# A change to a kernel

A Trainium2 kernel in raw Bass. Each change is traced through the code before it is run; then its result is given, and at the end why.

## The inputs

From the reference program:

~~~python
D_MODEL = 2048
BATCH = 1
SEQ = 256
DEPTH = 1
HEAD_DIM = 128
N_HEADS = D_MODEL // HEAD_DIM
MIX_W = N_HEADS * HEAD_DIM
A_HEADS = 3 * N_HEADS // 8
C_HEADS = N_HEADS // 4
B_HEADS = N_HEADS - A_HEADS - C_HEADS
A_W = A_HEADS * HEAD_DIM
B_W = B_HEADS * HEAD_DIM
C_W = C_HEADS * HEAD_DIM
DIL_PATTERNS = ((128, 1), (512, 4), (2048, 16))
BAND_BLK = 128
NSA_KV = 2
NSA_GROUP = B_HEADS // NSA_KV
KV_W = NSA_KV * HEAD_DIM
CMP_LEN = 32
CMP_STRIDE = 16
SLC_LEN = 64
SLC_TOPN = 8
NSA_WINDOW = 512
FORCE = 1e4
MOBA_BLK = 256
MOBA_TOPK = 3
GATHER_QBLK = 16
REL_BUCKETS = 32
REL_MAX_DIST = 1024
PEER_HEADS = 8
PEER_NKEYS = 128
PEER_EXPERTS = PEER_NKEYS * PEER_NKEYS
PEER_DQ = 256
PEER_TOPK = 16
PEER_TOKBLK = 128
PLE_DIM = 256
EPS = 1e-6
PROJ_SPLITS = (A_W, A_W, A_W, B_W, KV_W, KV_W, KV_W, KV_W, KV_W, KV_W, 3 * B_HEADS, C_W, C_W, C_W)
PROJ_COLS = sum(PROJ_SPLITS)
PROJ_BOUNDS = tuple(int(c) for c in np.cumsum(PROJ_SPLITS)[:-1])
_drawn_inputs = setup_inputs
def setup_inputs(seed: int = 0) -> dict:
    key = jax.random.key(seed)
    k = jax.random.split(key, 20)
    f32 = jnp.float32
    def nrm(kk, shape, scale):
        return jax.random.normal(kk, shape, f32) * scale
    return {
        'x': nrm(k[0], (BATCH, SEQ, D_MODEL), 1.0),
        'p': nrm(k[1], (DEPTH, BATCH, SEQ, PLE_DIM), 1.0),
        'ln_mix': 1.0 + nrm(k[2], (DEPTH, D_MODEL), 0.02),
        'w_in': nrm(k[3], (DEPTH, D_MODEL, PROJ_COLS), D_MODEL ** -0.5),
        'cmp_wk': nrm(k[4], (DEPTH, CMP_LEN, HEAD_DIM, HEAD_DIM), (CMP_LEN * HEAD_DIM) ** -0.5),
        'cmp_wv': nrm(k[5], (DEPTH, CMP_LEN, HEAD_DIM, HEAD_DIM), (CMP_LEN * HEAD_DIM) ** -0.5),
        'cmp_pos': nrm(k[6], (DEPTH, CMP_LEN, HEAD_DIM), 0.1),
        'out_norm': 1.0 + nrm(k[7], (DEPTH, MIX_W), 0.02),
        'w_out': nrm(k[8], (DEPTH, MIX_W, D_MODEL), MIX_W ** -0.5),
        'rel_bias': nrm(k[9], (REL_BUCKETS, N_HEADS), 0.5),
        'ln_ffn': 1.0 + nrm(k[10], (DEPTH, D_MODEL), 0.02),
        'peer_wq': nrm(k[11], (DEPTH, D_MODEL, PEER_HEADS * PEER_DQ), D_MODEL ** -0.5),
        'peer_keys': nrm(k[12], (DEPTH, PEER_HEADS, 2, PEER_NKEYS, PEER_DQ // 2), (PEER_DQ // 2) ** -0.5),
        'peer_u': nrm(k[13], (DEPTH, PEER_EXPERTS, D_MODEL), D_MODEL ** -0.5),
        'peer_v': nrm(k[14], (DEPTH, PEER_EXPERTS, D_MODEL), PEER_HEADS ** -0.5),
        'ln_ple': 1.0 + nrm(k[15], (DEPTH, D_MODEL), 0.02),
        'ple_gate': nrm(k[16], (DEPTH, D_MODEL, D_MODEL), D_MODEL ** -0.5),
        'ple_proj': nrm(k[17], (DEPTH, PLE_DIM, D_MODEL), PLE_DIM ** -0.5),
        'ln_final': 1.0 + nrm(k[18], (D_MODEL,), 0.02),
    }
def setup_inputs(seed=0):
    import zlib
    import numpy as np
    out = dict(_drawn_inputs(seed))
    spreads = {}
    factors = {'out_norm': 2.83, 'ln_ffn': 8.617, 'ln_ple': 64.0, 'ln_final': 8.126}
    for name, (base, spread) in spreads.items():
        noise = np.random.default_rng([zlib.crc32(name.encode()), seed]).standard_normal(out[name].shape)
        drawn = base * np.exp(spread * noise) if base else spread * noise
        out[name] = __import__('jax').numpy.asarray(drawn.astype(out[name].dtype))
    for name, factor in factors.items():
        out[name] = (out[name] * factor).astype(out[name].dtype)
    return out
~~~

## The kernel

This version passes the check below. Parts that the changes do not touch are left out, as marked.

~~~python
import math
import numpy as np
import concourse.bass as bass
from concourse import mybir
SEQ, D, HD = 256, 2048, 128
P = 128
TT = SEQ // P
KT = D // P
A_H, B_H, C_H, KV = 6, 6, 4, 2
NH = A_H + B_H + C_H
GROUP = B_H // KV
GATES = 3 * B_H
# ... lines 13 to 15 left out
PEER_H, NKEYS, TOPK = 8, 128, 16
PLE = 256
BUCKETS, MAX_DIST = 32, 1024
EPS = 1e-6
# ... lines 20 to 27 left out
KCC, VCC = QC + C_H, QC + 2 * C_H
UNITS = VCC + C_H
# ... lines 30 to 35 stand in the diff
QUARTERS = 4
VCOL = D // QUARTERS
# ... lines 38 to 41 left out
TOKB = 4
# ... lines 43 to 71 left out
class Steps:
    def __init__(self, eng, sem):
        self.eng, self.sem, self.n, self.base = eng, sem, 0, 0
    def did(self, ins):
        ins.then_inc(self.sem, 1)
        self.n += 1
    def wait(self):
        self.eng.wait_ge(self.sem, self.base + self.n)
# ... lines 80 to 83 left out
        self.before, self.per_turn = self.n, per_turn
# ... lines 85 to 88 left out
def build(nc, x, p, ln_mix, w_in, cmp_wk, cmp_wv, cmp_pos, out_norm, w_out, rel_bias, ln_ffn, peer_wq,
          peer_keys, peer_u, peer_v, ln_ple, ple_gate, ple_proj, ln_final, table, out):
    fp32, f32r, i32, u32 = mybir.dt.float32, mybir.dt.float32r, mybir.dt.int32, mybir.dt.uint32
    ALU, ACT, AX = mybir.AluOpType, mybir.ActivationFunctionType, mybir.AxisListType
    base = -(-nc.sbuf_base // 64) * 64
    size = {fp32: 4, f32r: 4, i32: 4, u32: 4}
    def at(name, offset, shape, dt=fp32):
        return nc.alloc_sbuf_tensor_at(name, shape, dt, offset=base + offset)
# ... lines 97 to 103 left out
    KB = 1024
    hres = at("hres", 0, [P, TT, D])
# ... lines 106 to 108 left out
    raw = [at(f"raw{r}", (40 + 8 * r) * KB, [P, CHUNK_K, CHUNK_C]) for r in range(RING)]
    whi = [at(f"whi{b}", (72 + 8 * b) * KB, [P, CHUNK_K, CHUNK_C], f32r) for b in range(2)]
    wlo = [at(f"wlo{b}", (88 + 8 * b) * KB, [P, CHUNK_K, CHUNK_C], f32r) for b in range(2)]
# ... lines 112 to 118 left out
    gatest = at("gatest", o_att + 3072, [GATES, SEQ])
    pts = [at(f"pts{b}", o_att + 7680 + b * 1536, [P, RLEN]) for b in range(2)]
    diag = [at(f"diag{b}", o_att + 10752 + b * 1024, [P, TT, P]) for b in range(2)]
    wcmp = [at("wk_cmp", 72 * KB, [P, CMP_LEN, HD]), at("wv_cmp", 120 * KB, [P, CMP_LEN, HD])]
    osq = at("osq", 136 * KB, [P, A_H + C_H, SEQ])
# ... lines 124 to 132 stand in the diff
    ptile = at("ptile", 32 * KB, [P, TT, PLE])
# ... lines 134 to 139 stand in the diff
    hot1 = [[at(f"hot1_{t}_{b}", o_spread[t] + 2 * b * KB, [P, TOKB, NKEYS]) for b in range(HOTS[t])]
            for t in range(TT)]
    hot2 = [[at(f"hot2_{t}_{b}", o_spread[t] + 2 * (HOTS[t] + b) * KB, [P, TOKB, NKEYS]) for b in range(HOTS[t])]
# ... lines 143 to 173 left out
    ident = place("ident", [P, P])
# ... lines 175 to 184 left out
    ssq = place("ssq", [P, TT])
    rstd = place("rstd", [P, TT])
# ... lines 187 to 205 left out
    gaint = place("gaint", [P, 2, KT])
    ssqs = place("ssqs", [P, TT, D // CHUNK_C])
# ... lines 208 to 212 left out
    bank = [banks[:, b, :] for b in range(8)]
# ... lines 214 to 224 left out
    gain_in = sem("gain_in")
    norms = ["mix", "ffn", "ple", "fin"]
    norm_sq = {n: sem(f"{n}_squared") for n in norms[:3]}
    norm_root = {n: sem(f"{n}_root") for n in norms[:3]}
    norm_done = {n: sem(f"{n}_normed") for n in norms}
    tr_done = {n: sem(f"{n}_transposed") for n in norms[:3]}
    tr_hi = {n: sem(f"{n}_xthi") for n in norms[:3]}
    tr_lo = {n: sem(f"{n}_xtlo") for n in norms[:3]}
    stages = ["in", "out", "wq", "gate"]
    landed = [sem(f"weights_landed{r}") for r in range(RING)]
    hi_ready = {s: sem(f"{s}_whi") for s in stages}
    lo_ready = {s: sem(f"{s}_wlo") for s in stages}
# ... lines 237 to 243 stand in the diff
    gate_tr, gate_sb, cmp_tr = sem("gates_transposed"), sem("gates_copied"), sem("cmp_values_transposed")
    xcmp_ready, cmp_mm, cmp_sb = sem("xcmp_ready"), sem("cmp_mm"), sem("cmp_sb")
# ... lines 246 to 250 left out
    kt_mm, kt_sb, sc_mm, sc_sb = sem("keys_transposed"), sem("keys_copied"), sem("key_scores"), sem("key_scores_copied")
    routed, gate_exp = sem("expert_rows"), sem("gate_exp")
    s1_ready, s1_read, chosen, unpacked = sem("step_scores"), sem("step_scores_read"), sem("experts_chosen"), sem("choices_unpacked")
    pick_step, nbest_ready, x_copied = sem("pick_step"), sem("nbest_ready"), sem("x_in_psum")
    fetched = [sem(f"rows_fetched{r}") for r in range(GRING)]
# ... lines 256 to 266 left out
    U_FETCHES = PEER_H * TT * TOPK // GRING
# ... lines 268 to 270 left out
    fin_root, v_final, sums_added = sem("final_root"), sem("v_last_products"), sem("v_sums_added")
    ple_sq, gained, fin_done = sem("ple_squares"), sem("gain_applied"), [sem(f"final_half{h}") for h in range(2)]
# ... lines 273 to 281 stand in the diff
    for c, call in enumerate(CALLS):
        if call[7]:
            HEAD_ORD[call[4]] = len(HEAD_ORD)
    LAST = {c: call[4] for c, call in enumerate(CALLS) if call[8]}
# ... lines 286 to 293 left out
    PAIRS = PEER_STEPS // 2
    HALF = PAIRS // TT
# ... lines 296 to 302 left out
    with block:
        @block.sync
        def _(sp):
            for tt in range(TT):
                sp.dma_start(hres[:, tt, :], x[0, tt * P:(tt + 1) * P, :]).then_inc(x_in, 16)
            sp.dma_start(gain[:, :], ln_mix[0:1, :].partition_broadcast(P)).then_inc(gain_in, 16)
            def stream(stage, ngroups, first_group, gap, after=None):
                w = weights_of(stage)
                cols = ngroups * CHUNK_C
                c0 = first_group * CHUNK_C + gap
                view = w[0, :, c0:c0 + cols].rearrange("(h k q) c -> q h k c", q=P, k=CHUNK_K)
                def turn(i, peeled):
                    for r in range(RING):
                        if not peeled:
                            sp.wait_ge(lo_ready[stage], (first_group // 2 + i) * RING + r - RING + 1)
                        elif after:
                            sp.wait_ge(lo_ready[after], 2 * NG[after] - RING + r + 1)
# ... lines 320 to 323 left out
                        sp.dma_start(raw[r][:, :, :], view[:, half, :, bass.ds(col, CHUNK_C)])\
                            .then_inc(landed[r], 16)
# ... lines 326 to 329 left out
                if stage == "gate":
                    sp.wait_ge(clo_ready, NKEYS)
                    sp.wait_ge(pp_out, 16)
                    sp.dma_start(pp[:, :, :], ppdram).then_inc(pp_in, 16)
# ... lines 334 to 337 left out
            stream("in", QC // 2, 0, 0)
            stream("in", (UNITS - QC) // 2, QC // 2, GATES)
            sp.wait_ge(mm_done["in"], 2 * NG["in"])
            sp.wait_ge(gate_mm, 1)
            for w, sb in ((cmp_wk, wcmp[0]), (cmp_wv, wcmp[1])):
                sp.dma_start(sb[:, :, :], w[0].rearrange("l d e -> d l e")).then_inc(wcmp_in, 16)
            stream("out", NG["out"], 0, 0, after="in")
            sp.wait_ge(s_biased, 2 * NC_)
# ... lines 346 to 354 stand in the diff
            sp.dma_start(ppdram, pp_made[:, :, :]).then_inc(pp_out, 16)
            sp.wait_ge(routed, PEER_STEPS)
            sp.wait_ge(spread_sb[0], SPREADS)
            vview = peer_v[0].rearrange("(c q) d -> q c d", q=P)
            def v_load(c, r):
                sp.dma_start(vraw[r % VRING][:, :], vview[:, bass.ds(c, 1), 0:VBLK * VCOL]
                             .rearrange("q o d -> q (o d)")).then_inc(v_landed[r % VRING], 16)
            for c in range(VBODY):
                if c >= VRING:
                    sp.wait_ge(v_lo_mm, c - VRING + 1)
                v_load(c, c)
            with sp.Fori(1, V_TURNS) as i:
                for r in range(VBODY):
                    sp.wait_ge(v_lo_mm, VBODY * i + r - VRING + 1)
                    v_load(VBODY * i + r, r)
            sp.wait_ge(clo_ready, NKEYS - VRING)
            stream("gate", NG["gate"], 0, 0)
            sp.dma_start(gain[:, :], ln_final[None, :].partition_broadcast(P)).then_inc(gain_in, 16)
            for half in range(2):
                for tt in range(TT):
                    cols = slice(half * D // 2, (half + 1) * D // 2)
                    sp.wait_ge(fin_done[half], (tt + 1) * (half + 1))
                    sp.dma_start(out[0, tt * P:(tt + 1) * P, cols], xn[:, tt, cols]).then_inc(out_sem, 16)
            sp.wait_ge(out_sem, 16 * 2 * TT)
        @block.gpsimd
        def _(pool):
            pool.memset(ident[:, :], 0.0).then_inc(pool_step, 1)
# ... lines 382 to 397 left out
            def split_first_lo(stage):
                pool.wait_ge(hi_ready[stage], 1)
                pool.tensor_tensor(wlo[0][:, :, :], raw[0][:, :, :], whi[0][:, :, :].bitcast(fp32), ALU.subtract)\
                    .then_inc(lo_ready[stage], 1)
# ... lines 402 to 436 left out
            def name_experts(s, b):
# ... lines 438 to 452 left out
                ps.did(pool.tensor_copy(slot_row[:, slots], row4[:, :]))
# ... lines 454 to 456 left out
            def fetch(pairs, peeled, last=False):
                for b in range(2):
                    s = pairs * 2 + b
                    if not peeled and b == 0:
# ... lines 461 to 472 stand in the diff
                            if k == PICK_AT:
                                unpack(s + 1)
                            if k == PICK_AT + 1:
# ... lines 476 to 487 stand in the diff
            ps.leave(PAIRS - 2)
            fetch(PAIRS - 1, False, last=True)
            quarters = peer_v[0].rearrange("e (f c) -> (e f) c", f=QUARTERS)
            def v_fetch(i, half, first=False):
# ... lines 492 to 531 left out
            for g in range(NG["gate"] - 1):
                pool.wait_ge(ple_added, g + 1)
                cols = slice(g * CHUNK_C, (g + 1) * CHUNK_C)
# ... lines 535 to 537 left out
        def _(act):
            def norm_sums(name):
                act.activation(xn[:, 0, :], hres[:, 0, :], ACT.Square, accum_out=ssq[:, 0:1]).then_inc(norm_sq[name], 1)
                act.wait_ge(norm_root[name], 1)
                act.activation(rstd[:, :], ssq[:, :], ACT.Sqrt).then_inc(norm_root[name], 1)
            def take_hi(name):
                for b in range(8):
                    tt, kb = b // 4, b % 4
                    act.wait_ge(tr_done[name], b + 1)
                    act.copy(xthi[:, 4 * kb:4 * kb + 4, tt * P:(tt + 1) * P],
                             bank[2 + b % 4][:, :].rearrange("p (a t) -> p a t", a=4)).then_inc(tr_hi[name], 1)
            def split_hi(stage, turn, r, peeled):
                act.wait_ge(landed[r], 16 * (TURNS_BEFORE[stage] + turn + 1))
                if not (peeled and r < 2):
                    act.wait_ge(mm_done[stage], RING * turn + r - 1)
                act.copy(whi[r % 2][:, :, :], raw[r][:, :, :]).then_inc(hi_ready[stage], 1)
# ... lines 554 to 578 left out
            def copy_to(dst, stage):
                def take(group, parity):
                    act.wait_ge(mm_done[stage], 2 * group + 2)
                    act.copy(dst[:, bass.ds(2 * group, 2), :],
                             bank[parity][:, :].rearrange("p (u t) -> p u t", u=2)).then_inc(evac[stage], 1)
                return take
# ... lines 585 to 594 left out
            def exps(c):
# ... lines 596 to 600 left out
                for tt, cols in ((0, slice(0, w0)), (1, slice(w0, w))):
                    act.activation(pb[c % 3][:, cols], sc[c % 2][:, cols], ACT.Exp, bias=negmax[c % 2][:, tt:tt + 1],
                                   accum_out=zsum[c % 2][:, tt:tt + 1]).then_inc(s_prob, 1)
            def copy_pt(c):
# ... lines 605 to 608 left out
                act.copy(pts[c % 2][0:rows_, 0:w], bank[4 + c % 2][0:rows_, 0:w]).then_inc(s_pts, 1)
            def head_out(c):
                h = LAST[c]
                act.wait_ge(s_pv, c + 1)
                act.copy(ot[:, h, :], bank[6 + HEAD_ORD[h] % 2][:, 0:SEQ]).then_inc(s_ot, 1)
# ... lines 614 to 617 left out
                act.activation(osq[:, n % SIDE, :], ot[:, h, :], ACT.Square).then_inc(g_sq, 1)
            def y_halves(n, a, b):
                g0 = GROUPS[n][0]
                act.wait_ge(y_ready, y_count(n, b))
                act.copy(xthi[:, a:b, :], ysc[n][:, a - g0:b - g0, :]).then_inc(y_hi, 1)
            for s in range(NC_ + 4):
# ... lines 624 to 632 left out
                if s == ROOT_STEP:
                    act.wait_ge(g_root, 2)
                    act.activation(orms[:, 0:2, :], orms[:, 0:2, :], ACT.Sqrt).then_inc(g_rstd, 1)
                for n in range(2):
                    if s == SCALE_STEP[n] + 3:
                        y_halves(n, *GROUPS[n])
            act.wait_ge(g_root, 3)
# ... lines 640 to 655 stand in the diff
                act.mul(nbest[:, :], best[:, 0:1], -1.0).then_inc(nbest_ready, 1)
                act.wait_ge(nbest_ready, s + 1)
                act.activation(gexp[b][:, :], best[:, :], ACT.Exp, bias=nbest[:, :], accum_out=gsum[b][:, :])\
                    .then_inc(gate_exp, 1)
            def step_scores(s, peeled):
                if not peeled:
                    act.wait_ge(s1_read, 4 * s)
                act.copy(s1[:, :, :], scores[:, bass.ds(s, 1), :, :].rearrange("p o c k -> p (o c) k"))\
                    .then_inc(s1_ready, 1)
            def copy_x(tt):
# ... lines 666 to 689 stand in the diff
            for n in range(8):
                act.wait_ge(pp_mm, n + 1)
# ... lines 692 to 698 stand in the diff
                act.copy(spread[:, tt, :, bass.ds(TOKB * q, TOKB)].rearrange("p i t -> p t i"),
                         bank[SPREAD_BANK[m % HOTS[tt]]][:, :].rearrange("p (t i) -> p t i", t=TOKB)).then_inc(spread_sb[tt], 1)
            def tile0_hots(q, m, peeled):
# ... lines 702 to 714 left out
                for a in range(TOKB):
                    act.activation(h[1][:, a, :], h[1][:, a, :], ACT.Copy,
                                   scale=tsl[0][:, 2, bass.ds(TOKB * q + a, 1)]).then_inc(hot_ready, 1)
            def peer(i, spreading, last, first=False):
                for b in range(2):
                    if b == 0 or not last:
                        route_exp(i + b, 1 - b, False)
                    if not last:
                        step_scores(2 * i + b + 2, False)
                    if spreading:
                        q = (2 * (i - HALF) + b) * PER_STEP
                        for m in range(PER_STEP):
                            tile0_hots(q + m, m, first and b == 0)
                            if m >= 1:
# ... lines 729 to 735 stand in the diff
            act.wait_ge(pp_out, 16)
            act.wait_ge(tsl_sb[0], 1)
            peer(HALF, True, False, first=True)
            with act.Fori(HALF + 1, PAIRS - 1) as i:
# ... lines 740 to 742 left out
            act.copy(tsl[1][:, :, :], bank[5][:, 0:3 * P].rearrange("p (a t) -> p a t", a=3)).then_inc(tsl_sb[1], 1)
# ... lines 744 to 747 left out
            def v_halves(i, r, peeled=False):
# ... lines 749 to 756 left out
                act.copy(vhi[r % 2][:, :], vraw[r % VRING][:, :]).then_inc(vhi_ready, 1)
# ... lines 758 to 762 left out
            for tt in range(TT):
                act.wait_ge(v_used, TT * SLOTS - TT + tt + 1)
                act.copy(hres[:, tt, VBLK * VCOL:D], v_sum[tt][:, :]).then_inc(peer_done, 1)
            act.wait_ge(clo_ready, NKEYS)
            for r in range(2):
                split_hi("gate", 0, r, True)
            act.wait_ge(small_sb, 3)
            for n, blk in enumerate(T_BLOCKS):
                for j in range(2):
                    act.wait_ge(tr_done["ple"], 2 * n + j + 1)
                    for u in range(2):
                        k = 4 * blk + 2 * j + u
                        act.activation(xthi[:, k, :], bank[T_BANKS[n % 2][j]][:, u * SEQ:(u + 1) * SEQ], ACT.Copy,
                                       scale=gaint[:, 1, k:k + 1]).then_inc(tr_hi["ple"], 1)
# ... lines 777 to 783 left out
            def group_squares(group):
                cols = bass.ds(group * CHUNK_C, CHUNK_C)
# ... lines 786 to 810 left out
        def _(dve):
# ... lines 812 to 822 left out
            def norm_piece(name, b):
                tt, cols = b // 4, slice(b % 4 * 512, (b % 4 + 1) * 512)
                dve.scalar_tensor_tensor(out=xn[:, tt, cols], in0=hres[:, tt, cols], scalar=rstd[:, tt:tt + 1],
                                         in1=gain[:, cols], op0=ALU.mult, op1=ALU.mult).then_inc(norm_done[name], 1)
# ... lines 827 to 832 left out
            def norm_and_split(name, turn):
                norm_scale(name, turn)
                for b in range(4):
                    norm_piece(name, b)
                for b in range(4):
                    norm_piece(name, 4 + b)
                    take_lo(name, b)
                for b in range(4, 8):
                    take_lo(name, b)
# ... lines 842 to 981 left out
            dve.wait_ge(hi_ready["out"], 1)
            dve.tensor_tensor(wlo[0][:, :, :], raw[0][:, :, :], whi[0][:, :, :].bitcast(fp32), ALU.subtract)\
                .then_inc(lo_ready["out"], 1)
# ... lines 985 to 987 left out
            for m, (a, b) in enumerate(NSA_PARTS):
                y_lo_half(2 + m, 2, a, b)
            def add_mixer(group, parity):
                dve.wait_ge(mm_done["out"], 2 * group + 2)
                cols = bass.ds(group * CHUNK_C, CHUNK_C)
# ... lines 993 to 1001 stand in the diff
                    dve.wait_ge(unpacked, 2 * s)
                dve.nop(nofuse=True)
                for c in range(2):
                    st.did(dve.max(top[:, c, 0:8], s1[:, c, :]))
            def next_keys():
                st.wait_apart()
                for c in range(2):
                    dve.max_index(topi[:, c, 0:8], top[:, c, 0:8], s1[:, c, :]).then_inc(s1_read, 1)
                    dve.match_replace(s2[:, c, :], top[:, c, 0:8], s1[:, c, :], TAKEN).then_inc(s1_read, 1)
            def all_keys(s):
                dve.wait_ge(s1_read, 4 * (s + 1))
                dve.nop(nofuse=True)
                for c in range(2):
                    st.did(dve.max(top[:, c, 8:16], s2[:, c, :]))
            def pairs_of_keys():
                st.wait_apart()
                for c in range(2):
                    st.did(dve.max_index(topi[:, c, 8:16], top[:, c, 8:16], s2[:, c, :]))
                st.did(dve.tensor_tensor(cand[:, :, :], top[:, 0, :, None].broadcast_to([P, TOPK, TOPK]),
                                         top[:, 1, None, :].broadcast_to([P, TOPK, TOPK]), ALU.add))
            c1 = cand[:, :, :].rearrange("p a b -> p (a b)")
            c2 = cand2[:, :, :].rearrange("p a b -> p (a b)")
            def best_pairs(s, peeled):
                st.wait_apart()
                if not peeled:
                    dve.wait_ge(gate_exp, s)
                    dve.nop(nofuse=True)
                st.did(dve.max(best[:, 0:8], c1))
            def next_pairs():
                st.wait_apart()
                st.did(dve.max_index(bestj[:, 0:8], best[:, 0:8], c1))
                st.did(dve.match_replace(c2, best[:, 0:8], c1, TAKEN))
                st.wait_apart()
                st.did(dve.max(best[:, 8:16], c2))
            def all_pairs():
                st.wait_apart()
                st.did(dve.max_index(bestj[:, 8:16], best[:, 8:16], c2))
            def split_pairs(s):
                st.wait()
                dve.tensor_scalar(bidx[:, 0, :], bestj[:, :], 4, None, ALU.logical_shift_right).then_inc(chosen, 1)
                dve.tensor_scalar(bidx[:, 1, :], bestj[:, :], TOPK - 1, None, ALU.bitwise_and).then_inc(chosen, 1)
            ROUTE_STEPS = 2 + 2 + 3 + 1 + 3 + 1
            def tile1_hots(i, m, peeled):
# ... lines 1045 to 1047 left out
                if m % 2:
                    dve.tensor_tensor(hot1[1][m][:, :, :], iota[:, None, :].broadcast_to([P, TOKB, NKEYS]),
                                      tsl[1][:, 0, bass.ds(TOKB * q, TOKB)][:, :, None]
                                      .broadcast_to([P, TOKB, NKEYS]), ALU.is_equal).then_inc(hot2_ready, 1)
                for a in range(TOKB):
                    t = TOKB * q + a
                    dve.tensor_scalar(hot2[1][m][:, a, :], iota[:, :], tsl[1][:, 1, bass.ds(t, 1)],
                                      tsl[1][:, 2, bass.ds(t, 1)], ALU.is_equal, ALU.mult).then_inc(hot2_ready, 1)
            def coefficients(s, b):
                dve.wait_ge(gate_exp, s + 1)
                st.did(dve.reciprocal(gsum[b][:, :], gsum[b][:, :]))
                st.wait()
                dve.wait_ge(gelu_ready, s + 1)
# ... lines 1061 to 1071 stand in the diff
                        coefficients(s - 1, 1 - b)
                    if not last:
                        if k == 0:
                            best_keys(s + 1, False)
                        if k == 1:
                            next_keys()
                            all_keys(s + 1)
                        if k == 2:
                            pairs_of_keys()
                            best_pairs(s + 1, False)
                        if k == 3:
                            next_pairs()
                        if k == 4:
# ... lines 1085 to 1104 stand in the diff
                    peer_step(i, b, 0)
            st.leave(HALF - 1)
            dve.wait_ge(x_copied, TT)
            with dve.Fori(HALF, PAIRS - 1) as i:
                st.enter(i - HALF, 2 * STEP_WORK)
                for b in range(2):
                    peer_step(i, b, 1)
# ... lines 1112 to 1122 left out
            for tt in range(TT):
                dve.tensor_copy(v_sum[tt][:, :], hres[:, tt, VBLK * VCOL:D]).then_inc(v_sums_set, 1)
            dve.wait_ge(v_sums_set, TT)
            def use_v_row(i, r, tt, peeled):
# ... lines 1127 to 1130 left out
                dve.scalar_tensor_tensor(out=v_sum[tt][:, :], in0=vrow[n % VROWS][:, :],
                                         scalar=slot_coef[:, bass.ds(VBODY * i + r + tt * SLOTS, 1)],
                                         in1=v_sum[tt][:, :], op0=ALU.mult, op1=ALU.add).then_inc(v_used, 1)
            def v_lows(i, r, peeled=False):
# ... lines 1135 to 1138 left out
                dve.tensor_tensor(clo[r % 2][:, :, :], spread[:, :, bass.ds(c, 1), :].rearrange("p a o t -> p a (o t)"),
                                  chi[r % 2][:, :, :].bitcast(fp32), ALU.subtract).then_inc(clo_ready, 1)
# ... lines 1141 to 1150 left out
            for n, b in enumerate(reversed(range(VBLK))):
                for tt in range(TT):
                    dve.wait_ge(v_final, TT * n + tt + 1)
                    cols = hres[:, tt, b * VCOL:(b + 1) * VCOL]
# ... lines 1155 to 1215 left out
        def _(pe):
            def transposes(name):
                for b in range(8):
                    tt, kb = b // 4, b % 4
                    pe.wait_ge(norm_done[name], b + 1)
                    if b >= 4:
                        pe.wait_ge(tr_lo[name], b - 3)
                    for a in range(4):
                        k = 4 * kb + a
                        last = pe.transpose(bank[2 + b % 4][:, a * P:(a + 1) * P], xn[:, tt, k * P:(k + 1) * P],
                                            ident[:, :])
                    last.then_inc(tr_done[name], 1)
# ... lines 1228 to 1253 left out
            def run(stage, before_last=None):
                for r in range(RING):
                    chunk(stage, 0, r, True)
                with pe.Fori(1, NG[stage] // 2 - 1) as i:
                    for r in range(RING):
                        chunk(stage, i, r, False)
                if before_last:
                    before_last()
                for r in range(RING):
                    chunk(stage, NG[stage] // 2 - 1, r, False)
# ... lines 1264 to 1329 left out
            def values(c):
# ... lines 1331 to 1338 left out
                if kind == "full":
                    pe.matmul(dst[:, 0:SEQ], pr[:, v, 0:P], pt[:, 0:SEQ], start=first, stop=False,
                              skip_group_check=True)
                    last = pe.matmul(dst[:, P:SEQ], pr[:, v, P:SEQ], pt[:, SEQ:RLEN], start=False, stop=final,
                                     skip_group_check=True)
                else:
                    pe.matmul(dst[:, 0:P], vcm[0:NCMP0, v, :], pt[0:NCMP0, 0:P], start=False, stop=False,
                              skip_group_check=True)
                    last = pe.matmul(dst[:, P:SEQ], vcm[0:NCMP, v, :], pt[0:NCMP, P:SEQ], start=False, stop=final,
                                     skip_group_check=True)
# ... lines 1349 to 1388 left out
                if s >= 1 and s - 5 in LAST and HEAD_ORD[LAST[s - 5]] >= SIDE:
                    add_squares(2, LAST[s - 5])
# ... lines 1391 to 1397 stand in the diff
                    pe.wait_ge(kt_sb, n - 1)
# ... lines 1399 to 1425 stand in the diff
                    last = pe.transpose(bank[2 + k][:, tt * P:(tt + 1) * P], ptile[:, tt, k * P:(k + 1) * P], ident[:, :])
                last.then_inc(pt2_mm, 1)
# ... lines 1428 to 1437 left out
            def transpose_slots(tt):
                pe.wait_ge(coef_ready, (tt + 1) * PEER_H)
                cols = slice(tt * SLOTS, (tt + 1) * SLOTS)
# ... lines 1441 to 1537 left out
~~~

## The check

Each version is built for the chip and then run in the instruction-level simulator with its race detector on. The run must end, and the outputs must be finite and agree with the reference within bounds. A version can fail by a data race, a semaphore race, a deadlock, NaN or inf, wrong values, a read of memory that it has not written, or a refusal by the build. The simulator fills memory that was never written with NaN and refuses most reads of bytes that still belong to an earlier tile. The race detector takes semaphore waits and drains, with what follows from them, as order. Queue order serves between TensorE's matmuls and transposes, except in the row-tile case below; on another engine it does not order a compute instruction's write after an earlier compute instruction's read, whatever the distance. It also counts as data races, when nothing orders them, two engines on one PSUM bank and 32-partition quadrant, reads included; two matmuls from different row tiles of one tiling mode into one bank and quadrant; and two Pool instructions in which different Q7 cores both read or both write the same 16 partitions, the cores being counted from each operand's start partition. A wait on an engine's compute instruction covers its earlier compute instructions. Most reads of SBUF or PSUM bytes last written under another tensor's name are refused, padding included.

## Change 1, to the kernel above

~~~diff
--- before.py
+++ after.py
@@ -30,6 +30,7 @@
 GATE_COL = QC * P
 V_UNITS = [*range(VA, VA + A_H), *range(VS, VS + KV), *range(VW, VW + KV), *range(VCC, VCC + C_H)]
 CHUNK_K, CHUNK_C = 8, 256
+WQ_K = 4
 RING = 4
 GRING = 8
 SLOTS = PEER_H * TOPK
@@ -124,9 +125,15 @@
     orms = at("orms", 146 * KB, [P, 3, SEQ])
     ysc = [at("ysc_dilated", 172 * KB, [P, A_H, SEQ]), at("ysc_moba", 178 * KB, [P, C_H, SEQ]),
            at("ysc_nsa", 150 * KB, [P, B_H, SEQ])]
-    qt = at("qt", 136 * KB, [P, 2 * PEER_H, SEQ])
-    keyst = at("keyst", 152 * KB, [P, 2 * PEER_H, NKEYS])
-    scores = at("scores", 160 * KB, [P, TT * PEER_H, 2, NKEYS])
+    wqraw = [at(f"wqraw{r}", (40 + 4 * r) * KB, [P, WQ_K, CHUNK_C]) for r in range(RING)]
+    wqlo = [at(f"wqlo{r}", (40 + 4 * r) * KB, [P, WQ_K, CHUNK_C], f32r) for r in range(RING)]
+    wqhi = [at(f"wqhi{b}", (56 + 4 * b) * KB, [P, WQ_K, CHUNK_C], f32r) for b in range(2)]
+    xfhi = at("xfhi", 136 * KB, [P, KT, SEQ], f32r)
+    xflo = at("xflo", 152 * KB, [P, KT, SEQ], f32r)
+    fsq = [at(f"fsq{b}", (168 + 2 * b) * KB, [P, TT, CHUNK_C]) for b in range(4)]
+    qt = at("qt", 64 * KB, [P, 4, 2, SEQ])
+    keyst = at("keyst", 190 * KB, [P, 2 * PEER_H, NKEYS])
+    scores = at("scores", 168 * KB, [P, TT * PEER_H, 2, NKEYS])
     keys = at("keys", 176 * KB, [P, 2 * PEER_H, HD])
     pproj = at("pproj", 40 * KB, [P, PLE // P, D])
     pp_made = at("pp_made", 56 * KB, [P, TT, D])
@@ -134,6 +141,7 @@
     ptt = at("ptt", 34 * KB, [P, PLE // P, SEQ])
     spread = at("spread", 32 * KB, [P, TT, NKEYS, P])
     rows = [at(f"rows{r}", (96 + 8 * r) * KB, [P, D]) for r in range(GRING)]
+    early_rows = rows[:5] + [at(f"early_rows{r}", (72 + 8 * (r - 5)) * KB, [P, D]) for r in range(5, GRING)]
     HOTS = [2, 4]
     o_spread = [190 * KB, 160 * KB]
     tsl = [at("tsl0", 198 * KB, [P, 3, P]), at("tsl1", 201 * KB, [P, 3, P])]
@@ -237,7 +245,8 @@
     mm_done = {s: sem(f"{s}_products") for s in stages}
     evac = {s: sem(f"{s}_evacuated") for s in stages}
     NG = {"in": UNITS * P // CHUNK_C, "out": D // CHUNK_C, "wq": D // CHUNK_C, "gate": D // CHUNK_C}
-    TURNS_BEFORE = {s: sum(NG[t] // 2 for t in stages[:n]) for n, s in enumerate(stages)}
+    TURNS = {s: NG[s] // 2 for s in stages} | {"wq": NG["wq"]}
+    TURNS_BEFORE = {s: sum(TURNS[t] for t in stages[:n]) for n, s in enumerate(stages)}
     small_tr, small_sb = sem("small_transposed"), sem("small_copied")
     r_mm, r_sb, r_out, bias_in = sem("r_mm"), sem("r_sb"), sem("r_out"), sem("bias_in")
     gate_hi, gate_lo, gate_mm, gate_sig = sem("gate_hi"), sem("gate_lo"), sem("gate_mm"), sem("gate_sig")
@@ -273,9 +282,6 @@
     T_BLOCKS = (3, 2, 1, 0)
     T_BANKS = [(6, 7), (2, 5)]
     CALLS = calls()
-    SCORE_ORDER = list(enumerate((0, 1, 4, 5, 2, 3, 6, 7)))
-    EARLY_SCORES, LATE_SCORES = SCORE_ORDER[:4], SCORE_ORDER[4:]
-    OVER_QUERIES = (136 - 96) // 8
     NC_ = len(CALLS)
     CMP_STEP, CMP_PARTS = 4, 4
     HEAD_ORD = {}
@@ -346,9 +352,17 @@
             sp.dma_start(gain[:, :], ln_ffn[0:1, :].partition_broadcast(P)).then_inc(gain_in, 16)
             sp.wait_ge(y_lo, 4)
             sp.dma_start(keys[:, :, :], peer_keys[0].rearrange("h c k d -> k (h c) d")).then_inc(keys_in, 16)
-            stream("wq", NG["wq"], 0, 0, after="out")
-            sp.wait_ge(norm_done["ffn"], 4 * TT)
-            sp.wait_ge(lo_ready["wq"], 2 * NG["wq"] - 2)
+            wqview = peer_wq[0].rearrange("(r k q) c -> q r k c", q=P, k=WQ_K)
+            for g in range(NG["wq"]):
+                for r in range(RING):
+                    if g == 0:
+                        sp.wait_ge(lo_ready["out"], 2 * NG["out"] - RING + r // 2 + 1)
+                    else:
+                        sp.wait_ge(mm_done["wq"], RING * (g - 1) + r + 1)
+                    sp.dma_start(wqraw[r][:, :, :], wqview[:, r, :, g * CHUNK_C:(g + 1) * CHUNK_C])\
+                        .then_inc(landed[r], 16)
+            sp.wait_ge(norm_done["ffn"], 1 + 4 * TT)
+            sp.wait_ge(mm_done["wq"], RING * NG["wq"])
             sp.dma_start(ptile[:, :, :], p[0, 0].rearrange("(t q) c -> q t c", q=P)).then_inc(p_in, 16)
             sp.dma_start(pproj[:, :, :], ple_proj[0].rearrange("(k q) c -> q k c", q=P)).then_inc(pproj_in, 16)
             sp.wait_ge(pp_sb, 8)
@@ -461,12 +475,11 @@
                         pool.nop(nofuse=True)
                     for k in range(TOPK):
                         slot = k % GRING
-                        if peeled and b == 0 and k == OVER_QUERIES:
-                            pool.wait_ge(sc_mm, 8)
                         if not (peeled and b == 0 and k < GRING):
                             pool.wait_ge(eaten, s * TOPK + k - GRING + 1)
                         pool.nop(nofuse=True)
-                        pool.indirect_dma_start(rows[slot][:, :], None, peer_u[0],
+                        dst = early_rows[slot] if peeled else rows[slot]
+                        pool.indirect_dma_start(dst[:, :], None, peer_u[0],
                                                 bass.IndirectOffsetOnAxis(ap=expert[b][:, k:k + 1], axis=0))\
                             .then_inc(fetched[slot], 16)
                         if b == 0 or not last:
@@ -476,12 +489,12 @@
                                 look_up()
                             if k == PICK_AT + 2:
                                 name_experts(s + 1, 1 - b)
-            split_first_lo("wq")
             unpack(0)
             look_up()
             name_experts(0, 0)
-            pool.wait_ge(mm_done["wq"], 2 * NG["wq"])
+            pool.wait_ge(mm_done["out"], 2 * NG["out"])
             fetch(0, True)
+            pool.wait_ge(mm_done["wq"], RING * NG["wq"])
             with pool.Fori(1, PAIRS - 1) as i:
                 ps.enter(i - 1, 2 * PICK_STEPS)
                 fetch(i, False)
@@ -640,16 +653,58 @@
             act.activation(orms[:, 2, :], orms[:, 2, :], ACT.Sqrt).then_inc(g_rstd, 1)
             for a, b in NSA_PARTS:
                 y_halves(2, a, b)
-            run("out", None, presplit=2)
-            act.wait_ge(mm_done["out"], 2 * NG["out"] - 1)
-            split_hi("wq", 0, 0, True)
-            act.wait_ge(evac["out"], NG["out"])
-            norm_sums("ffn")
-            for n in range(4):
+            def rows_hi(g):
+                act.wait_ge(tr_done["ffn"], g + 1)
+                for u in range(2):
+                    k = 2 * g + u
+                    act.activation(xfhi[:, k, :], bank[2 + g % 2][:, u * SEQ:(u + 1) * SEQ], ACT.Copy,
+                                   scale=gaint[:, 0, k:k + 1]).then_inc(tr_hi["ffn"], 1)
+            def row_squares(g):
+                act.wait_ge(evac["out"], g + 1)
+                if g >= 4:
+                    act.wait_ge(norm_sq["ffn"], TT * (g - 3))
+                cols = slice(g * CHUNK_C, (g + 1) * CHUNK_C)
+                for tt in range(TT):
+                    act.activation(fsq[g % 4][:, tt, :], hres[:, tt, cols], ACT.Square,
+                                   accum_out=ssqs[:, tt, g:g + 1]).then_inc(norm_sq["ffn"], 1)
+            def wq_hi(j):
+                act.wait_ge(landed[j % RING], 16 * (TURNS_BEFORE["wq"] + j // RING + 1))
+                if j == 0:
+                    act.wait_ge(lo_ready["out"], 2 * NG["out"] - 1)
+                if j >= 2:
+                    act.wait_ge(mm_done["wq"], j - 1)
+                act.copy(wqhi[j % 2][:, :, :], wqraw[j % RING][:, :, :]).then_inc(hi_ready["wq"], 1)
+            def take_keys(n):
                 act.wait_ge(kt_mm, n + 1)
                 act.copy(keyst[:, 4 * n:4 * n + 4, :], bank[6 + n % 2][:, :].rearrange("p (a k) -> p a k", a=4))\
                     .then_inc(kt_sb, 1)
-            take_hi("ffn")
+            act.wait_ge(small_sb, 3)
+            for g in range(NG["out"]):
+                for r in range(2):
+                    if g > 0:
+                        split_hi("out", g // 2, 2 * (g % 2) + r, g == 1)
+                if g >= 1:
+                    rows_hi(g - 1)
+                    row_squares(g - 1)
+            wq_hi(0)
+            wq_hi(1)
+            take_keys(0)
+            take_keys(1)
+            rows_hi(NG["out"] - 1)
+            row_squares(NG["out"] - 1)
+            take_keys(2)
+            take_keys(3)
+            def take_queries(g):
+                act.wait_ge(mm_done["wq"], RING * (g + 1))
+                if g >= 4:
+                    act.wait_ge(sc_mm, g - 3)
+                act.copy(qt[:, g % 4, :, :], bank[g % 2][:, :].rearrange("p (u t) -> p u t", u=2)).then_inc(evac["wq"], 1)
+            def take_scores(g):
+                act.wait_ge(sc_mm, g + 1)
+                for tt in range(TT):
+                    act.activation(scores[:, tt * PEER_H + g, :, :],
+                                   bank[2 + g % 2][:, 2 * tt * NKEYS:2 * (tt + 1) * NKEYS].rearrange("p (c k) -> p c k", c=2),
+                                   ACT.Copy, scale=rstd[:, tt:tt + 1]).then_inc(sc_sb, 1)
             def route_exp(turn, b, peeled):
                 s = 2 * turn + b
                 act.wait_ge(chosen, 2 * (s + 1))
@@ -666,24 +721,57 @@
                 act.copy(xps[tt][:, :], xn[:, tt, :]).then_inc(x_copied, 1)
             def copy_first_x():
                 act.wait_ge(kt_sb, 4)
-                act.wait_ge(tr_lo["ffn"], 8)
+                act.wait_ge(norm_done["ffn"], 1 + 4)
                 copy_x(0)
-            def take_scores(order):
-                for j, n in order:
-                    act.wait_ge(sc_mm, j + 1)
-                    act.copy(scores[:, 2 * n:2 * n + 2, :, :],
-                             bank[2 + j % 2][:, :].rearrange("p (s c k) -> p s c k", s=2, c=2)).then_inc(sc_sb, 1)
-            def first_scores():
-                take_scores(EARLY_SCORES)
-                act.wait_ge(sc_sb, 1)
-                step_scores(0, True)
-            run("wq", copy_to(qt, "wq"), presplit=1, beside_first=copy_first_x, beside=first_scores,
-                after_splits=lambda: route_exp(0, 0, True))
-            step_scores(1, False)
-            take_scores(LATE_SCORES)
+            def wq_group(g, middle=None):
+                for r in range(RING):
+                    if g > 0 or r >= 2:
+                        wq_hi(RING * g + r)
+                    if r == 1 and g >= 1:
+                        take_queries(g - 1)
+                    if r == 2 and g >= 1:
+                        take_scores(g - 1)
+                    if middle:
+                        middle(r)
+            def root(r):
+                if r == 1:
+                    act.wait_ge(norm_root["ffn"], 1)
+                    act.activation(rstd[:, :], ssq[:, :], ACT.Sqrt).then_inc(norm_root["ffn"], 1)
+                if r == 3:
+                    act.wait_ge(norm_done["ffn"], 1)
+            def first_step_scores(r):
+                if r == 2:
+                    act.wait_ge(sc_sb, TT)
+                    step_scores(0, True)
+            def first_x(r):
+                if r == 1:
+                    copy_first_x()
+            def first_exp(r):
+                if r == 0:
+                    route_exp(0, 0, True)
+                    act.wait_ge(sc_sb, 2 * TT)
+                    step_scores(1, False)
+            def second_exp(r):
+                if r == 2:
+                    route_exp(0, 1, False)
+                    step_scores(2, False)
+            wq_group(0, root)
+            wq_group(1, first_step_scores)
+            wq_group(2, first_x)
+            wq_group(3, first_exp)
+            wq_group(4)
+            wq_group(5, second_exp)
+            wq_group(6)
+            wq_group(7)
+            take_queries(NG["wq"] - 1)
+            take_scores(NG["wq"] - 1)
             def gelu(turn, b):
                 act.wait_ge(eaten, (2 * turn + b + 1) * TOPK)
                 act.activation(gel[b][:, :], dots[b][:, :], ACT.Gelu).then_inc(gelu_ready, 1)
+            gelu(0, 0)
+            route_exp(1, 0, False)
+            step_scores(3, False)
+            gelu(0, 1)
             for k in range(PLE // P):
                 act.wait_ge(pt2_mm, k + 1)
                 act.copy(ptt[:, k, :], bank[2 + k][:, 0:SEQ]).then_inc(pt2_sb, 1)
@@ -692,7 +780,8 @@
                 tt, cb = n // 4, n % 4
                 act.copy(pp_made[:, tt, cb * 512:(cb + 1) * 512], bank[n % 2][:, :]).then_inc(pp_sb, 1)
             act.wait_ge(pp_sb, 8)
-            act.wait_ge(sc_sb, 8)
+            act.wait_ge(sc_sb, TT * PEER_H)
+            act.wait_ge(norm_done["ffn"], 1 + 4 * TT)
             copy_x(1)
             def take_spread(tt, q, m):
                 act.wait_ge(spread_mm[tt], q + 1)
@@ -729,7 +818,7 @@
                                 take_spread(0, q + m - 1, m - 1)
                         take_spread(0, q + PER_STEP - 1, PER_STEP - 1)
                     gelu(i, b)
-            with act.Fori(0, HALF) as i:
+            with act.Fori(1, HALF) as i:
                 peer(i, False, False)
             act.wait_ge(tsl_mm[0], 1)
             act.copy(tsl[0][:, :, :], bank[5][:, 0:3 * P].rearrange("p (a t) -> p a t", a=3)).then_inc(tsl_sb[0], 1)
@@ -993,9 +1082,32 @@
                 dve.tensor_tensor(hres[:, :, cols], hres[:, :, cols],
                                   bank[parity][:, :].rearrange("p (t c) -> p t c", t=TT), ALU.add)\
                     .then_inc(evac["out"], 1)
-            run("out", add_mixer, first_split=True)
-            dve.wait_ge(evac["out"], NG["out"])
-            norm_and_split("ffn", 1)
+            def out_lo(j):
+                dve.wait_ge(hi_ready["out"], j + 1)
+                dve.tensor_tensor(wlo[j % 2][:, :, :], raw[j % RING][:, :, :], whi[j % 2][:, :, :].bitcast(fp32),
+                                  ALU.subtract).then_inc(lo_ready["out"], 1)
+            def rows_lo(g):
+                dve.wait_ge(tr_hi["ffn"], 2 * (g + 1))
+                for u in range(2):
+                    k = 2 * g + u
+                    dve.scalar_tensor_tensor(out=xflo[:, k, :], in0=bank[2 + g % 2][:, u * SEQ:(u + 1) * SEQ],
+                                             scalar=gaint[:, 0, k:k + 1], in1=xfhi[:, k, :].bitcast(fp32),
+                                             op0=ALU.mult, op1=ALU.subtract).then_inc(tr_lo["ffn"], 1)
+            def wq_lo(j):
+                dve.wait_ge(hi_ready["wq"], j + 1)
+                dve.tensor_tensor(wqlo[j % RING][:, :, :], wqraw[j % RING][:, :, :], wqhi[j % 2][:, :, :].bitcast(fp32),
+                                  ALU.subtract).then_inc(lo_ready["wq"], 1)
+            for g in range(NG["out"]):
+                if g > 0:
+                    out_lo(2 * g)
+                    add_mixer(g - 1, (g - 1) % 2)
+                out_lo(2 * g + 1)
+                if g > 0:
+                    rows_lo(g - 1)
+            wq_lo(0)
+            wq_lo(1)
+            add_mixer(NG["out"] - 1, 1)
+            rows_lo(NG["out"] - 1)
             def best_keys(s, peeled):
                 dve.wait_ge(s1_ready, s + 1)
                 if not peeled:
@@ -1061,11 +1173,11 @@
                 dve.scalar_tensor_tensor(out=slot_coef[:, bass.ds(s * TOPK, TOPK)], in0=gel[b][:, :],
                                          scalar=gsum[b][:, :], in1=gexp[b][:, :], op0=ALU.mult, op1=ALU.mult)\
                     .then_inc(coef_ready, 1)
-            def peer_step(turn, b, tt, first=False, last=False):
+            def peer_step(turn, b, tt, first=False, last=False, ring=rows, beside=None):
                 s = 2 * turn + b
                 for k in range(TOPK):
                     dve.wait_ge(fetched[k % GRING], (s * (TOPK // GRING) + k // GRING + 1) * 16)
-                    r = rows[k % GRING]
+                    r = ring[k % GRING]
                     dve.scalar_tensor_tensor(out=r[:, :], in0=r[:, :], scalar=1.0, in1=xps[tt][:, :], op0=ALU.mult,
                                              op1=ALU.mult, accum_out=dots[b][:, k:k + 1]).then_inc(eaten, 1)
                     if k == 4 and not first:
@@ -1085,20 +1197,41 @@
                             all_pairs()
                         if k == 5:
                             split_pairs(s + 1)
+                    if beside:
+                        beside(k)
             STEP_WORK = ROUTE_STEPS + 1
-            def first_route():
-                best_keys(0, True)
-                next_keys()
-                all_keys(0)
-                pairs_of_keys()
-                best_pairs(0, True)
-                next_pairs()
-                all_pairs()
-                split_pairs(0)
-            run("wq", None, first_split=True, beside=first_route)
+            dve.wait_ge(norm_sq["ffn"], TT * NG["out"])
+            st.did(dve.tensor_reduce(ssq[:, :], ssqs[:, :, :], AX.X, ALU.add))
+            st.wait()
+            dve.tensor_scalar(ssq[:, :], ssq[:, :], 1.0 / D, EPS, ALU.mult, ALU.add).then_inc(norm_root["ffn"], 1)
+            wq_lo(2)
+            dve.wait_ge(norm_root["ffn"], 2)
+            dve.reciprocal(rstd[:, :], rstd[:, :]).then_inc(norm_done["ffn"], 1)
+            wq_lo(3)
+            dve.wait_ge(norm_done["ffn"], 1)
+            dve.wait_ge(gain_in, 32)
+            for tt in range(TT):
+                wq_lo(4 + tt)
+                for b in range(4):
+                    norm_piece("ffn", 4 * tt + b)
+            wq_lo(6)
+            best_keys(0, True)
+            wq_lo(7)
+            next_keys()
+            all_keys(0)
+            wq_lo(8)
+            pairs_of_keys()
+            best_pairs(0, True)
+            wq_lo(9)
+            next_pairs()
+            wq_lo(10)
+            all_pairs()
+            split_pairs(0)
+            for j in range(11, 16):
+                wq_lo(j)
             dve.wait_ge(x_copied, 1)
-            peer_step(0, 0, 0, first=True)
-            peer_step(0, 1, 0)
+            peer_step(0, 0, 0, first=True, ring=early_rows, beside=lambda k: wq_lo(16 + k))
+            peer_step(0, 1, 0, ring=early_rows)
             with dve.Fori(1, HALF) as i:
                 st.enter(i - 1, 2 * STEP_WORK)
                 for b in range(2):
@@ -1391,7 +1524,21 @@
             add_squares(2, LAST[NC_ - 1])
             pe.wait_ge(y_lo, 4)
             pe.wait_ge(cmp_sb, 5)
-            run("out")
+            def transpose_rows(g):
+                pe.wait_ge(evac["out"], g + 1)
+                if g >= 2:
+                    pe.wait_ge(tr_lo["ffn"], 2 * (g - 1))
+                for u in range(2):
+                    k = 2 * g + u
+                    for tt in range(TT):
+                        last = pe.transpose(bank[2 + g % 2][:, u * SEQ + tt * P:u * SEQ + (tt + 1) * P],
+                                            hres[:, tt, k * P:(k + 1) * P], ident[:, :])
+                last.then_inc(tr_done["ffn"], 1)
+            for g in range(NG["out"]):
+                chunk("out", g // 2, 2 * (g % 2), g < 2)
+                if g >= 1:
+                    transpose_rows(g - 1)
+                chunk("out", g // 2, 2 * (g % 2) + 1, g < 2)
             pe.wait_ge(keys_in, 16)
             for n in range(4):
                 if n >= 2:
@@ -1399,27 +1546,43 @@
                 for a in range(4):
                     last = pe.transpose(bank[6 + n % 2][:, a * P:(a + 1) * P], keys[:, 4 * n + a, :], ident[:, :])
                 last.then_inc(kt_mm, 1)
-            transposes("ffn")
-            pe.wait_ge(tr_lo["ffn"], 8)
-            pe.wait_ge(evac["out"], NG["out"])
-            def key_scores(order):
-                for j, n in order:
-                    tt, h0 = n // 4, 2 * (n % 4)
-                    if j >= 2:
-                        pe.wait_ge(sc_sb, j - 1)
-                    for a in range(4):
-                        hc = 2 * h0 + a
-                        last = pe.matmul(bank[2 + j % 2][:, a * P:(a + 1) * P], qt[:, hc, tt * P:(tt + 1) * P],
-                                         keyst[:, hc, :], start=True, stop=True)
-                    last.then_inc(sc_mm, 1)
-            def early_scores():
-                pe.wait_ge(kt_sb, 4)
-                pe.wait_ge(evac["wq"], 4)
-                key_scores(EARLY_SCORES)
-            run("wq", before_last=early_scores)
-            pe.wait_ge(evac["wq"], NG["wq"])
-            key_scores(LATE_SCORES)
-            pe.wait_ge(sc_sb, 8)
+                if n == 1:
+                    transpose_rows(NG["out"] - 1)
+            def key_scores(g):
+                pe.wait_ge(evac["wq"], g + 1)
+                if g == 0:
+                    pe.wait_ge(kt_sb, 4)
+                if g >= 2:
+                    pe.wait_ge(sc_sb, TT * (g - 1))
+                for tt in range(TT):
+                    for c in range(2):
+                        last = pe.matmul(bank[2 + g % 2][:, (2 * tt + c) * NKEYS:(2 * tt + c + 1) * NKEYS],
+                                         qt[:, g % 4, c, tt * P:(tt + 1) * P], keyst[:, 2 * g + c, :],
+                                         start=True, stop=True)
+                last.then_inc(sc_mm, 1)
+            for g in range(NG["wq"]):
+                acc = bank[g % 2]
+                for r in range(RING):
+                    pe.wait_ge(lo_ready["wq"], RING * g + r + 1)
+                    if g == 0:
+                        pe.wait_ge(tr_lo["ffn"], WQ_K * (r + 1))
+                    if g == 0 and r == 0:
+                        pe.wait_ge(evac["out"], NG["out"])
+                    if g >= 2 and r == 0:
+                        pe.wait_ge(evac["wq"], g - 1)
+                    for k in range(WQ_K):
+                        kk = WQ_K * r + k
+                        for u in range(2):
+                            cols = slice(u * P, (u + 1) * P)
+                            hi, lo = wqhi[r % 2][:, k, cols], wqlo[r][:, k, cols]
+                            for n, (a, b) in enumerate([(hi, xfhi[:, kk, :]), (hi, xflo[:, kk, :]), (lo, xfhi[:, kk, :])]):
+                                last = pe.matmul(acc[:, u * SEQ:(u + 1) * SEQ], a, b, start=kk == 0 and u == 0 and n == 0,
+                                                 stop=kk == KT - 1 and n == 2, skip_group_check=True)
+                    last.then_inc(mm_done["wq"], 1)
+                    if r == 0 and g >= 1:
+                        key_scores(g - 1)
+            key_scores(NG["wq"] - 1)
+            pe.wait_ge(sc_sb, TT * PEER_H)
             pe.wait_ge(p_in, 16)
             for k in range(PLE // P):
                 for tt in range(TT):
~~~

### Trace

1. The hunks in order.
- `WQ_K = 4` is new.
- Buffers: `wqraw`/`wqlo` share 40–56 KB, `wqhi` 56–64, `qt` shrinks to 64–72, `xfhi` 136–152, `xflo` 152–168, `fsq` 168–176, `scores` 168–184, `keyst` 190–198.
- `early_rows` is `rows[:5]` (96–136) plus 72–96.
- `TURNS["wq"]` becomes 8. The SCORE_ORDER constants go.
- SP gets its own wq loader.
- Pool drops `split_first_lo("wq")` and waits on `mm_done["out"]`, later on `mm_done["wq"]`.
- ACT gets unrolled out and wq loops (`rows_hi`, `row_squares`, `wq_hi`, `take_queries`, `take_scores`), and `peer` starts at 1.
- DVE gets `out_lo`, `rows_lo`, `wq_lo` and inline routing.
- PE transposes raw `hres` into banks 2/3, computes wq into banks 0/1 and scores into banks 2/3.

2. Space reuse at 40–72 KB. SP waits `2*NG["out"] - RING + r // 2 + 1` = 13, 13, 14, 14. `wqraw[0..1]` lie in `raw[0]` (last chunk 12, low half at count 13); `wqraw[2..3]` lie in `raw[1]` (count 14). `wqhi` lies in `raw[2]`, and `wq_hi(0)` waits for 15. `qt` lies in `raw[3]`; its first write follows `mm_done["wq"]` 4, which follows DVE's chunk 15. All are covered.

3. `wqlo[r]` overlays `wqraw[r]`. `wq_lo(j)` waits `hi_ready` j+1, so ACT has read the raw bytes; DVE writes elementwise over its own input under the name PE reads. The next DMA into the slot waits `mm_done["wq"] >= RING*(g-1)+r+1`, the product of chunk j-4. `wqhi[j%2]` is rewritten after `mm_done` j-1, which covers chunk j-2 and DVE's read of it.

4. The out loop. ACT skips splits at g=0 because chunks 0 and 1 were presplit (`presplit=2` before). DVE has already made low half 0 (`wlo[0]`), then `out_lo(1)`. Trip g=1: ACT splits r=2,3 waiting for `mm_done` 1 and 2; DVE runs `out_lo(2)`, `add_mixer(0)`, `out_lo(3)`, `rows_lo(0)`; PE runs chunk 2, `transpose_rows(0)` (`evac` 1), chunk 3. ACT's `rows_hi(0)` needs `tr_done` 1. No cycle. Trip g=2 splits at `mm_done` 3 and 4. Trip 7 gives chunks 14 and 15, so `lo_ready["out"]` ends at 16.

5. Banks 2/3 during the rows. ACT reads first, DVE waits `tr_hi` 2(g+1), and PE returns after `tr_lo` 2(g-1), exactly both units of g-2. Two engines never share a bank unordered. `rows_lo` has one PSUM input, so the operands are legal.

6. End of out. DVE issues `wq_lo(0)`, `wq_lo(1)` before `add_mixer(7)`. Can that lock? ACT issues `wq_hi(0)`, `wq_hi(1)` after `row_squares(6)`, needing only landed data and `lo_ready["out"]` 15. PE transposes keys n=0,1, then `transpose_rows(7)` on `evac` 8; ACT takes keys 0,1, then the last rows, then keys 2,3. PE's n=2 wait is `kt_sb` 1. This closes.

7. Overlays above 136 KB. `osq`, `orms` and `ysc` readers finish before PE passes `y_lo` 4, and ACT/DVE writes of `xfhi`, `xflo`, `fsq` follow PE's transposes. `scores` tile 1 covers `keys` (176–184): `take_scores(0)` is after `take_keys(3)`, so PE's key transposes are done. `scores` over `fsq` is an ACT write over ACT writes, but `norm_root` 1 depends on DVE's wait for `norm_sq` 16, so it is ordered. `row_squares(4)` waits `norm_sq` 2 before reusing `fsq[0]`.

8. Norm. Square counts are 8×2=16. DVE reduces `ssqs`, waits on `st`, raises `norm_root` to 1; ACT's root makes 2; DVE's reciprocal makes `norm_done` 1. ACT waits for it at group 0, r=3, before any `take_scores`. ACT's r=1 wait stands before `wq_hi(2)`, and DVE raises `norm_root` before `wq_lo(2)`: no cycle. The pieces then take `norm_done` to 9, matching `1 + 4 * TT`; `gain_in` 32 is mix plus ffn.

9. wq groups. PE group g needs `evac["wq"]` g-1 for its bank; `key_scores(g)` runs after chunk 4(g+1) and needs `evac` g+1, given by `take_queries(g)` at r=1, which needs `mm_done` 4(g+1). At r=2 `wq_hi(4g+6)` needs chunk 4g+4, then `take_scores(g)`. `qt[g%4]` is rewritten after `sc_mm` g-3. `key_scores(g>=2)` waits `sc_sb` 2(g-1). Last trip: `take_queries(7)`, `take_scores(7)` close it at `evac` 8 and `sc_sb` 16. One start per wq bank clears all bits, so u=1 overwrites; the score matmuls use separate columns without accumulation, as the Trainium skill's PSUM page allows.

10. Routing interleave. `best_keys(0)` follows `wq_lo(6)`; it needs `step_scores(0)` at group 1, r=2, after `wq_hi(6)` (`mm_done` 5). `copy_first_x` at group 2, r=1 needs `norm_done` 5: set before `wq_lo(6)`. `route_exp(0,0)` at group 3 follows `wq_hi(12)`, which needs `wq_lo(11-1)` and `wq_lo(10)` products up to chunk 10, `mm_done` 11; `split_pairs(0)` precedes `wq_lo(11)`. No cycle.

11. In `peer_step(0,0)` k=0 needs `s1_ready` 2 (group 3, r=0), and `wq_lo(16+k)` covers 16 to 31. Group 5, r=2 has `wq_hi(22)` needing `mm_done` 21 (chunk 20, low half at k=4), then `route_exp(0,1)` needs `chosen` 4, made at k=5. `best_pairs(1)` needs `gate_exp` 1: done. `gelu(0,0)` needs `eaten` 16 and does not depend on step 1, whose k=4 coefficients wait for it. The hoisted calls equal the old `peer(0)`.

12. `step_scores(2)` has no own wait for `scores[2]`, ACT reading ACT's writes. `take_scores(4)` just before it waits `sc_mm` 5, and PE's `key_scores(4)` waited `sc_sb` 6, so the write is ordered. `step_scores(1)` waits `sc_sb` 4 directly.

13. Row fetches. The peeled fetch fills 72–136 after all out products; `whi`, `wlo` are then dead. Who holds 104–136 is left out, except `wv_cmp`; the wq products no longer need the old normed pair. The loop's `rows[5..7]` (136–160) wait on `mm_done["wq"]` 32, which frees `xfhi`, `xflo`. DVE reads `ring=early_rows` for both peeled steps.

14. Later tenants. `ptile` and `pproj` wait for `norm_done` 9 and 32 products. `pp_made` over `qt` and `wqhi` follows PE's last use. gate's landed target uses `TURNS_BEFORE` with 8 turns: 8 loads per ring slot match.

15. Does `gaint[:, 0, k]` hold ln_ffn? Its loading is left out and no hunk touches it. The shown old code used only index 1, for ple; index 0 could conceivably be another gain such as out_norm, which would give wrong values. The printed lines do not show it; `act.wait_ge(small_sb, 3)` at least orders its read.

16. Weighing: no race, cycle or unwritten read appears in the printed lines. The riskiest new access is the low half written over `wqraw` at 40–56 KB, closed by `mm_done["wq"]` before each reload. The remaining doubt is the content of `gaint[:, 0, :]`, which would show as F. A pass is forecast.

Verdict before the run: it passes the check (chance of passing: 66 in 100).

### Result

The version failed with a semaphore race.

~~~text
SemaphoreRace: SP (I-384) increments semaphore 130:weights_landed1 from 256 to 272 and is not ordered after Activation (I-2270)'s wait for it >= 256, which can be met by SP (I-358) (incremented it to 256) and also by this update: on hardware the wait may pass after either.
~~~

## Trying a fix

`SP (I-384)` is the first wq load into `wqraw[1]`: it raises `weights_landed1` from 256 to 272. `Activation (I-2270)` is `split_hi("out", 3, 1, False)`: 12 turns of "in" and 4 of "out" make its target 16 × 16 = 256, met properly by I-358, the load of chunk 13. The change's `r // 2` makes the new load wait only for `lo_ready["out"]` 13, chunk 12's low half. Step 2 checked bytes, but the semaphore still belongs to chunk 12 + r. Slots 2 and 3 slip likewise: they wait for 14 and need 15 and 16. A repair must order each increment after that slot's last out wait. Chunk 12 + r's low half follows its ACT split, so `r + 1` supplies this without new semaphores.

~~~diff
--- before.py
+++ after.py
@@ -357,5 +357,5 @@
                 for r in range(RING):
                     if g == 0:
-                        sp.wait_ge(lo_ready["out"], 2 * NG["out"] - RING + r // 2 + 1)
+                        sp.wait_ge(lo_ready["out"], 2 * NG["out"] - RING + r + 1)
                     else:
                         sp.wait_ge(mm_done["wq"], RING * (g - 1) + r + 1)
~~~

The first loads now wait for 13, 14, 15 and 16, each after ACT's wait on the same slot. Later loads follow `mm_done["wq"]` for the slot's previous chunk, hence its split. No cycle arises: DVE issues `out_lo(15)` before `wq_lo(0)`, and ACT issues all out splits before `wq_hi(0)`. Space and counts are unchanged. The remaining risk is a fault hidden behind this one, such as the in-place low halves or an overlay in left-out lines. Chance of passing: 77 in 100.

The patched version passed the check.

The run confirms the fault and the cure, though not on a chip; the three later counts were tested only together. The loads into slots 1 to 3 now wait one or two counts longer than their bytes require. "A repair must order each increment after that slot's last out wait" is too strong: order after the increments which that wait counts, or a separate semaphore for the wq loads, would also serve.

## Why change 1 failed

An increment that a wait does not count is safe when it is ordered after the wait or after the increments counted. The Trainium skill's DMA page gives the ground: with two DMAs in flight on one semaphore, a threshold can pass before the earlier has landed. A chip could thus copy part of `raw[1]` stale. Before the change, `2 * NG[after] - RING + r + 1` protected each slot.

The trace in hindsight. Step 16's finding of no race in the printed lines is false, because step 2 stopped short. Step 2 worked out "13, 13, 14, 14" correctly, tested these counts only against the bytes, and ended "All are covered". The bytes are safe, but each load also does `.then_inc(landed[r], 16)`, on a semaphore that `split_hi` may still be waiting on for "out". It was assumed that a wait which frees the memory also frees the semaphore.

The halved tile size suggested `r // 2`, but `landed[r]` remained one per slot. Asking which low half shows that ACT has passed its last "out" wait on each slot would have shown it.

Step 14 checked only that the counts of `landed` add up for "gate", not who waits at the handover. The doubt in step 15 about `gaint[:, 0, k]` concerns lines that the patched version keeps, and its values agreed.

To carry over. When a change moves a DMA ring to new buffers but keeps its completion semaphores, check each reused semaphore apart from the bytes: the first new load on it must be ordered after the last old wait on it, or after the increments which that wait counts.
